# A change to a kernel

A Trainium2 kernel in raw Bass. Each change is traced through the code before it is run; then its result is given, and at the end why.

## The inputs

From the reference program:

~~~python
D_MODEL = 1024
BATCH = 1
SEQ = 256
DEPTH = 2
HEAD_DIM = 64
ROPE_THETA = 500000.0
ROT_DIM = HEAD_DIM // 4
GRID_W = 64
EPS = 1e-6
NEG_INF = -1e30
QBLK = 128
A_HEADS = 3 * D_MODEL // (4 * HEAD_DIM)
A_WIDTH = A_HEADS * HEAD_DIM
A_PATTERNS = ((128, 1), (512, 4), (2048, 16))
B_GROUP_DIM = 64
B_GROUPS = D_MODEL // (4 * B_GROUP_DIM)
B_WIDTH = B_GROUPS * B_GROUP_DIM
B_CHUNK = 128
EVEN_IN = 3 * A_WIDTH + 2 * B_WIDTH
C_HEADS = D_MODEL // (2 * HEAD_DIM)
C_Q_RANK = D_MODEL // 4
C_KV_RANK = D_MODEL // 8
C_NOPE = HEAD_DIM
C_ROPE = HEAD_DIM // 2
C_V = HEAD_DIM
D_HEADS = D_MODEL // (2 * HEAD_DIM)
D_KV_HEADS = 2
D_GROUP = D_HEADS // D_KV_HEADS
D_THETA = 10000.0
ODD_IN = C_Q_RANK + C_KV_RANK + C_ROPE + (D_HEADS + 2 * D_KV_HEADS) * HEAD_DIM
N_EXPERTS = 16
EC_FACTOR = 2
EXPERT_FF = 512
N_Q_HEADS = 8
N_KV_HEADS = 2
GROUP = N_Q_HEADS // N_KV_HEADS
WINDOW = 128
ATTN_BLOCK = WINDOW
Q_WIDTH = N_Q_HEADS * HEAD_DIM
KV_WIDTH = N_KV_HEADS * HEAD_DIM
def setup_inputs(seed=0):
    out = dict(first_inputs(seed))
    for name, value in second_inputs(seed + 1).items():
        if name != "x":
            out[name + "_2"] = value
    return out
def setup_inputs(seed=0):
    import zlib
    import numpy as np
    out = dict(_drawn_inputs(seed))
    spreads = {}
    factors = {'even_gmlp_norm': 2.966,
     'even_b_spatial': 2.881,
     'odd_cq_norm': 8.0,
     'odd_ckv_norm': 8.0,
     'odd_dq_norm': 8.0,
     'odd_dk_norm': 8.0,
     'norm_ffn1_2': 4.677,
     'norm_mix_2': 3.495,
     'norm_ffn2_2': 5.541,
     'attn_sinks_2': 18.126,
     'conv_ln_g_2': 22.343,
     'conv_ln_b_2': 23.126,
     'gate_a_b_2': 51.319,
     'gate_x_b_2': 33.801,
     'norm_final_2': 22.141,
     'conv_b_b_2': 8.0,
     'lru_conv_b_2': 4.944,
     'rel_bias_2': 3.226}
    for name, (base, spread) in spreads.items():
        noise = np.random.default_rng([zlib.crc32(name.encode()), seed]).standard_normal(out[name].shape)
        drawn = base * np.exp(spread * noise) if base else spread * noise
        out[name] = jnp.asarray(drawn.astype(out[name].dtype))
    for name, factor in factors.items():
        out[name] = (out[name] * factor).astype(out[name].dtype)
    return out
~~~

## The kernel

This version passes the check below. Parts that the changes do not touch are left out, as marked.

~~~python
from contextlib import ExitStack
import concourse.bass as bass
import numpy as np
from concourse import mybir
F32 = mybir.dt.float32
F32R = mybir.dt.float32r
ACT = mybir.ActivationFunctionType
ALU = mybir.AluOpType
AX = mybir.AxisListType
P = 128
T = 256
NT = T // P
D = 1024
KD = D // P
SLOT = 4096
# ... lines 16 to 18 left out
E, CAP = 16, 32
GRP = P // CAP
FF = 2816
FT = FF // P
UNITS = 3 * FT
UNIT = SLOT // 4
SPLIT = 4
# ... lines 26 to 29 left out
LW = 4
HELD = ((2, 0), (2, 1), (2, 2), (3, 0))
AHEAD = len(HELD)
STAGES = [("a_in", 6), ("a_out", 2), ("moe0", 3 * E - AHEAD), ("c_in", 3), ("c_up", 1), ("c_out", 2), ("moe1", 3 * E - AHEAD),
          ("ffn0", 17), ("s_in", 4), ("s_out", 2), ("ffn1", 17), ("ffn2", 17), ("r_in", 4), ("r_gate", 1),
          ("r_out", 2), ("ffn3", 17)]
START, N_SLOTS = {}, 0
for _name, _n in STAGES:
    START[_name] = N_SLOTS
    N_SLOTS += _n
PARAMS = [("gains", 10 * KD), ("router", 2 * KD * E), ("gmlp", 256), ("wsT", 4 * P), ("bs", 4), ("cgain", 3),
          ("dgain", 640), ("sinks", 16), ("relb", 8), ("convw", 4 * KW), ("convb", 4), ("lng", 4), ("lnb", 4),
          ("rconvw", KD * LW), ("rconvb", KD), ("gab", KD), ("gxb", KD), ("lam", KD)]
# ... lines 43 to 45 left out
    at, out = 0, {}
# ... lines 47 to 53 left out
def build(nc, stream, ahead, params, consts, buckets, final_rows, x_in, out):
    ctx = ExitStack()
    with ctx:
        def sb(name, shape, dt=F32):
            return ctx.enter_context(nc.sbuf_tensor(name, shape, dt))
        def sem(name):
            return ctx.enter_context(nc.semaphore(name))
        ring = sb("ring", [P, RING, SLOT])
        x = sb("x", [P, NT, D])
        xn_base = nc.sbuf_base
        xn = sb("xn", [P, NT, D])
        hT_base = nc.sbuf_base
        hT = sb("hT", [P, KD, T])
        cat_base = nc.sbuf_base
        cat = sb("cat", [P, NT, D])
        par = sb("par", [P, NPARAM])
        con = sb("con", [P, NCONST])
        work_base = nc.sbuf_base
# ... lines 72 to 77 stand in the diff
        def pc(name):
            return par[:, PCOL[name][0]:PCOL[name][1]]
        def cc(name):
            return con[:, CCOL[name][0]:CCOL[name][1]]
        ident, flip = cc("ident"), cc("flip")
        gains = pc("gains").rearrange("p (n k) -> p n k", k=KD)
        W = work
        def region(at, shape):
            n = int(np.prod(shape))
# ... lines 87 to 91 left out
            return ap
        def part(name, base, at, shape):
            return nc.alloc_sbuf_tensor_at(name, [P] + shape, F32R, offset=base + 4 * at)
        hT_hi = part("hT_hi", hT_base, 0, [KD, T])
# ... lines 96 to 102 stand in the diff
        const_in = sem("const_in")
        params_in = sem("params_in")
        x_loaded = sem("x_loaded")
        slot_in = [sem(f"slot_in{i}") for i in range(RING)]
# ... lines 107 to 122 left out
        dve_step = sem("dve_step")
# ... lines 124 to 154 left out
        unit_used = sem("unit_used")
# ... lines 156 to 158 left out
        wide_done = sem("wide_done")
        wide_act, wide_dve = sem("wide_act"), sem("wide_dve")
        bucket_in = sem("bucket_in")
        spread_done = sem("spread_done")
        spread_ready = sem("spread_ready")
        spread_out = sem("spread_out")
        rows_in = sem("rows_in")
        rec_in = sem("rec_in")
        v_turned = sem("v_turned")
        v_out = sem("v_out")
        silu_done = sem("silu_done")
        tap_done = sem("tap_done")
        conv_done = sem("conv_done")
        conv_turned = sem("conv_turned")
# ... lines 173 to 178 left out
        rec_hi, rec_lo = sem("rec_hi"), sem("rec_lo")
# ... lines 180 to 184 left out
        def slot(n):
            return ring[:, n % RING, :]
        def loaded(eng, n):
            eng.wait_ge(slot_in[n % RING], 16 * (n // RING + 1))
        def used(eng, n):
            eng.wait_ge(slot_used[n % RING], n // RING + 1)
        def release(ins, n):
            ins.then_inc(slot_used[n % RING], 1)
        dve_steps = [0]
        def step(eng, ins):
            ins.then_inc(dve_step, 1)
            dve_steps[0] += 1
            eng.wait_ge(dve_step, dve_steps[0])
        def norm_groups(q):
            groups = []
            for b in range(4):
                pieces = [(xn[:, t, (2 * b + kk) * P:(2 * b + kk + 1) * P], kk * T + t * P, P, P)
                          for kk in range(2) for t in range(NT)]
                outs = [(hT[:, 2 * b + kk, :], (P, kk * T, T), gains[:, q, 2 * b + kk:2 * b + kk + 1])
                        for kk in range(2)]
                groups.append((pieces, outs))
            return groups
        def gated_group():
            pieces = [(uA[:, t, kk * P:(kk + 1) * P], kk * T + t * P, P, P) for kk in range(2) for t in range(NT)]
            return [(pieces, [])]
        def cat_groups(first):
            groups = []
            for b in range(first, 4):
                pieces = [(cat[:, t, (2 * b + kk) * P:(2 * b + kk + 1) * P], kk * T + t * P, P, P)
                          for kk in range(2) for t in range(NT)]
                groups.append((pieces, [(hT[:, 2 * b:2 * b + 2, :].rearrange("p a b -> p (a b)"), (P, 0, 512), None)]))
            return groups
        def pair_groups(blocks, backward=()):
            groups = []
            for i in range(0, len(blocks), 2):
                pieces, outs = [], []
                for kk, (src, rows, dst) in enumerate(blocks[i:i + 2]):
                    pieces += [(src(t), kk * T + (1 - t if i in backward else t) * P, rows, P) for t in range(NT)]
# ... lines 223 to 273 left out
        pad_r = region(2048, (KD, T + LW - 1))
        pad_rf = W[:, 2048:2048 + KD * (T + LW - 1)]
# ... lines 276 to 278 left out
        tnh = region(10264, (KD, T))
        spare = pad_rf[:, 0:2048].rearrange("p (a b) -> p a b", a=KD)
# ... lines 281 to 285 left out
        ybuf = region(12544, (D,))
# ... lines 287 to 298 left out
        TURNS, TURN_AT = [], {}
        for name, groups in (("n0", norm_groups(0)), ("a", A_GROUPS), ("cat_a", gated_group()), ("n1", norm_groups(1)),
                             ("n2", norm_groups(2)), ("c1", C1_GROUPS), ("c2", C2_GROUPS), ("c3", C3_GROUPS),
                             ("n3", norm_groups(3)), ("n4", norm_groups(4)), ("n5", norm_groups(5)),
                             ("s1", S1_GROUPS), ("cat_s", cat_groups(2)), ("n6", norm_groups(6)),
# ... lines 304 to 310 stand in the diff
                signal = turn_lo if name in SPLIT_TURNS else turn_out[g % 2]
                totals[signal.name] = totals.get(signal.name, 0) + 1
                TURN_DONE.append((signal, totals[signal.name]))
        def turn_pe(pe, name, lo=0, hi=None):
            first, end = TURN_AT[name]
            for g in range(first + lo, end if hi is None else first + hi):
                if g >= 4:
                    pe.wait_ge(*TURN_DONE[g - 4])
# ... lines 319 to 325 left out
        def turn_evac(eng, which, name):
            for g in range(*TURN_AT[name]):
# ... lines 328 to 330 left out
                for dst, (rows, at, n), gain in TURNS[g][1]:
                    src = bank[g % 4][0:rows, at:at + n]
                    if which == 0:
                        last = nc.scalar.activation(dst, src, ACT.Copy, scale=1.0 if gain is None else gain)
                    elif gain is None:
# ... lines 336 to 339 left out
        CAT_FROM = {"cat_a": 3, "cat_s": 2}
        def split_evac(eng, which, name, j):
            g = TURN_AT[name][0] + j - CAT_FROM.get(name, 0)
            if which == 0:
                eng.wait_ge(turned, g + 1)
            else:
                eng.wait_ge(turn_hi, TURN_DONE[g][1])
            low = cat_lo if name.startswith("cat") else norm_lo
            for kk in range(2):
                k = 2 * j + kk
                src, high = bank[g % 4][:, kk * T:(kk + 1) * T], hT_hi[:, k, :]
                gain = None if name.startswith("cat") else gains[:, int(name[1:]), k:k + 1]
                if which == 0:
                    last = nc.scalar.activation(high, src, ACT.Copy, scale=1.0 if gain is None else gain)
                elif gain is None:
                    last = nc.vector.tensor_tensor(low[:, k, :], src, high.bitcast(F32), ALU.subtract)
                else:
                    last = nc.vector.scalar_tensor_tensor(low[:, k, :], src, gain, high.bitcast(F32), ALU.mult,
                                                          ALU.subtract)
            last.then_inc(turn_lo if which else turn_hi, 1)
        def turns_out(eng, name):
            first, end = TURN_AT[name]
            for g in range(max(first, end - 2), end):
                eng.wait_ge(*TURN_DONE[g])
# ... lines 364 to 366 left out
            return max(3 * f, 1)
        def down_unit(f):
            return min(3 * f + 4, UNITS - 1)
# ... lines 370 to 376 stand in the diff
            return sum(1 for i in range(u + 1) if not slot_end(name, i))
        FOLLOWS_UNITS = ("ffn1", "ffn2")
        UNIT_BASE, LOW_BASE = {}, {}
        for name in STAGE_UNITS:
            UNIT_BASE[name] = sum(STAGE_UNITS[i] for i in UNIT_BASE)
            LOW_BASE[name] = sum(low_count(i, STAGE_UNITS[i] - 1) for i in LOW_BASE)
# ... lines 383 to 398 stand in the diff
            n = START[name] + u // 4
            v.wait_ge(hi_done, UNIT_BASE[name] + u + 1 + PASS_UNITS * it)
            low = nc.vector.tensor_tensor(low_buf(name, u), raw_unit(name, u), high_buf(name, u).bitcast(F32),
                                          ALU.subtract)
            low.then_inc(slot_used[n % RING] if slot_end(name, u) else lo_done, 1)
        def high_ready(pe, name, u, it=0):
            pe.wait_ge(hi_done, UNIT_BASE[name] + u + 1 + PASS_UNITS * it)
        def low_ready(pe, name, u, it=0):
            n = START[name] + u // 4
            if slot_end(name, u):
                pe.wait_ge(slot_used[n % RING], n // RING + 1 + it)
            else:
                pe.wait_ge(lo_done, LOW_BASE[name] + low_count(name, u) + (PASS_UNITS - RING) * it)
        PROJ, PROJ_AT = [], {}
        SPLIT_PROJ = {"a_in": "n0", "a_out": "cat_a", "c_in": "n2", "c_out": "cat_c", "s_out": "cat_s", "r_out": None}
        TURNED_FROM = {"cat_a": 3, "cat_c": 4, "cat_s": 2}
        def left_ready(pe, name, j):
            turns = SPLIT_PROJ[name]
            if turns is None:
                pe.wait_ge(rec_lo, j + 1)
            elif j < TURNED_FROM.get(turns, 0):
                pe.wait_ge(cat_low, PAIR_AT[turns[-1]] + 2 * j + 2)
            else:
                pe.wait_ge(*TURN_DONE[TURN_AT[turns][0] + j - TURNED_FROM.get(turns, 0)])
        def plain(n, width, last=True):
            w = slot(n).rearrange("p (k n) -> p k n", k=KD)
            return (n, KD, lambda k: w[:, k, 0:width], lambda k, t: hT[:, k, t * P:(t + 1) * P], width, last)
        def up(n, tiles, first, base, stride, width, last):
            return (n, tiles, lambda k: slot(n)[:, base + k * stride:base + k * stride + width],
                    lambda k, t: cT[:, first + k, t * P:(t + 1) * P], width, last)
# ... lines 429 to 431 left out
        n = START["a_in"]
        stage("a_in", [plain(n + c, 512 if c < 5 else 256) for c in range(6)])
        stage("a_out", [plain(START["a_out"] + c, 512) for c in range(2)])
        n = START["c_in"]
        stage("c_in", [plain(n, 416), plain(n + 1, 512), plain(n + 2, 256)])
        n = START["c_up"]
        stage("c_up", [up(n, 2, 0, 0, 768, 512, False), up(n, 2, 0, 512, 768, 256, False),
                       up(n, 1, 2, 1536, 0, 512, False), up(n, 1, 2, 2048, 0, 512, True)])
        stage("c_out", [plain(START["c_out"] + c, 512) for c in range(2)])
        n = START["s_in"]
        stage("s_in", [plain(n + 2, 512), plain(n + 3, 256)])
        stage("s_out", [plain(START["s_out"] + c, 512) for c in range(2)])
        stage("r_out", [plain(START["r_out"] + c, 512) for c in range(2)])
        LAST_ADDS = {PROJ_AT[s][1] - 1 for s in ("a_out", "c_out", "s_out", "r_out")}
# ... lines 446 to 451 left out
        UNCOUNTED = (PROJ_AT["c_in"][0] + 1, PROJ_AT["c_in"][0] + 2)
        def proj_bank(m, t):
            return bank[(4 if split_stage(m) else 0) + 2 * t + m % 2]
        def freed(m, t):
            return sum(1 for i in range(m + 1) if i not in UNCOUNTED and not (i in LAST_ADDS and (t == 1 or split_stage(i)[0] in TAILS)))
        def proj_pe(pe, name):
            for m in range(*PROJ_AT[name]):
                n, tiles, rhs, lhs, width, last_use = PROJ[m]
                loaded(pe, n)
                for t in range(NT):
                    if m >= 2 and m not in (PROJ_AT["c_up"][0], PROJ_AT["c_up"][0] + 1):
                        ge(pe, proj_free[t], freed(m - 2, t))
                    for k in range(tiles):
                        mm = nc.tensor.matmul(proj_bank(m, t)[:, 0:width], lhs(k, t), rhs(k),
                                              start=(k == 0), stop=(k == tiles - 1))
                    if t == 1 and last_use:
                        release(mm, n)
                    else:
                        mm.then_inc(proj_done[t], 1)
# ... lines 471 to 476 stand in the diff
                    if m >= 2:
                        ge(pe, proj_free[t], freed(m - 2, t))
                if m in LAST_ADDS and name in TAILS:
                    for t in range(NT):
                        for j in range(4):
                            u = 4 * (m - first) + j
                            high = high_buf(name, u).rearrange("p (k c) -> p k c", k=2)
                            low = low_buf(name, u).rearrange("p (k c) -> p k c", k=2)
# ... lines 485 to 494 stand in the diff
                                mm.then_inc(unit_used, 1)
                        if t == 0:
                            mm.then_inc(tail_done, 1)
                    continue
                for j in range(4):
                    u = 4 * (m - first) + j
                    high = high_buf(name, u).rearrange("p (k c) -> p k c", k=2)
                    low = low_buf(name, u).rearrange("p (k c) -> p k c", k=2)
                    if m == first:
                        left_ready(pe, name, j)
# ... lines 505 to 518 stand in the diff
                    if after is not None:
                        after(m - first, j)
        def split_proj(eng, which, name, dst=None, midway=None, after=None, among=None, evac=None):
            first, end = PROJ_AT[name]
            part_of = split_low if which else split_high
            for j in range(4):
                if j == 2 and midway is not None:
                    midway()
                if j >= TURNED_FROM.get(SPLIT_PROJ[name], 0):
                    if evac is not None:
                        evac(eng, j)
                    elif name not in ("a_out", "s_out"):
                        split_evac(eng, which, SPLIT_PROJ[name], j)
                if j >= EARLY or name not in STAGE_AFTER.values():
                    part_of(eng, name, j)
            for m in range(first, end):
                if m + 1 < end:
                    for j in range(4):
                        part_of(eng, name, 4 * (m + 1 - first) + j)
                        if among is not None:
                            among(m - first, j)
                if dst is not None and dst(m - first) is not None:
                    proj_copy_one(eng, m, which, dst(m - first))
                if after is not None:
                    after(m - first)
        def proj_out(eng, m, t):
            if split_stage(m):
                name, c = split_stage(m)
                eng.wait_ge(unit_used, UNIT_BASE[name] + 4 * c + 4)
            elif t == 1 and PROJ[m][5]:
                used(eng, PROJ[m][0])
            else:
                eng.wait_ge(proj_done[t], sum(1 for i in range(m + 1)
                                              if not (t == 1 and PROJ[i][5]) and split_stage(i) is None))
        def proj_copy_one(eng, m, t, dst, scalar=None):
            proj_out(eng, m, t)
            src = proj_bank(m, t)[:, 0:PROJ[m][4]]
            if len(dst.shape) == 3:
                src = src.rearrange("p (h c) -> p h c", h=dst.shape[1])
            if t == 0 or scalar:
                nc.scalar.activation(dst, src, ACT.Copy).then_inc(proj_free[t], 1)
# ... lines 560 to 569 left out
        def residual_add(v, name):
            first, end = PROJ_AT[name]
            for m in range(first, end):
                for t in range(NT):
# ... lines 574 to 579 left out
                    add = nc.vector.tensor_tensor(xs, proj_bank(m, t)[:, :], xs, ALU.add)
# ... lines 581 to 586 left out
        TAILS = ["a_out", "c_out", "ffn0", "s_out", "ffn1", "ffn2", "ffn3"]
        PARTS, TAIL_AT, count, tails = {}, {}, 0, 0
        for p, name in ((1, "a_out"), (2, "moe0"), (3, "c_out"), (4, "moe1"), (6, "ffn0"), (7, "s_out"), (8, "ffn1"),
                        (9, "ffn2"), (10, "r_out"), (11, "ffn3")):
# ... lines 591 to 604 left out
                    tails += 3
        PARTS[0] = [X_SOURCE[0]] * 3
        POWERS = {name: i for i, name in enumerate(
            ["n0", "gmlp", "n1", "n2", "latents", "heads_q", "heads_k", "n3", "f0", "n5", "ln", "n6", "n7", "n8", "n9", "f1"])}
# ... lines 609 to 615 stand in the diff
            if STAGE_AFTER.get(name) in FOLLOWS_UNITS:
                for u in range(EARLY):
                    split_high(act, STAGE_AFTER[name], u)
            for i in range(3):
# ... lines 620 to 623 left out
                nc.scalar.activation(scratch[:, 512 * (i % 2):512 * (i % 2) + 512], x[:, t, cols], ACT.Square, scale=D ** -0.5,
                                     accum_out=stat[:, SS + i:SS + i + 1]).then_inc(sq_act, 1)
            if STAGE_AFTER.get(name) not in (None, *FOLLOWS_UNITS):
                act.wait_ge(*X_SOURCE[p])
                split_high(act, STAGE_AFTER[name], 0)
            if name is not None:
                act.wait_ge(power_out, POWERS[name] + 1)
                xn_act(act, RS)
                if STAGE_AFTER.get(name) not in (None, *FOLLOWS_UNITS):
                    split_high(act, STAGE_AFTER[name], 1)
        def xn_act(act, at, src=None):
            for half in range(2):
                cols = slice(512 * half, 512 * half + 512)
                nc.scalar.activation(xn[:, 0, cols], (x[:, 0, :] if src is None else src)[:, cols], ACT.Copy,
                                     scale=stat[:, at:at + 1]).then_inc(xn_done[0], 1)
        def xn_dve(v, at, src=None):
            for half in range(2):
                cols = slice(512 * half, 512 * half + 512)
                nc.vector.tensor_scalar(xn[:, 1, cols], (x[:, 1, :] if src is None else src)[:, cols],
# ... lines 643 to 647 left out
        def norm_root(v, p, name):
            v.wait_ge(*X_SOURCE[p])
            nc.vector.tensor_tensor_reduce(xn[:, 1, 512:1024], x[:, 1, 512:1024], x[:, 1, 512:1024], 1.0 / D, 0.0,
# ... lines 651 to 656 left out
        def norm_dve(v, p, q):
            stage = STAGE_AFTER.get(f"n{q}")
            norm_root(v, p, f"n{q}")
            xn_dve(v, RS)
            if stage is not None and stage not in FOLLOWS_UNITS:
                for u in range(EARLY):
                    split_low(v, stage, u)
            if f"n{q}" not in SPLIT_TURNS:
                turn_evac(v, 1, f"n{q}")
        def ahead_low(v, stage):
            for u in range(EARLY):
                split_low(v, stage, u)
# ... lines 669 to 812 left out
        def probsT_act(act, name, i):
            g = PAIR_AT[name] + i
            ge(act, heads_done, g - 1)
            for hh in range(2):
                act.wait_ge(probs_turned, 2 * g + hh + 1)
                nc.scalar.activation(PROBS_T[name][:, g % 2, hh * 512:(hh + 1) * 512], bank[hh][:, :],
                                     ACT.Copy).then_inc(probsT_done, 1)
        def heads_hi_act(act, name, i):
            g = PAIR_AT[name] + i
            act.wait_ge(heads_done, g + 1)
            nc.scalar.activation(hT_hi[:, i, :], bank[2 + g % 2][:, 0:T], ACT.Copy).then_inc(cat_hi, 1)
# ... lines 824 to 979 left out
        def a_mix_pe(pe):
# ... lines 981 to 997 left out
            def gated_turn():
                turn_pe(pe, "cat_a")
                pe.wait_ge(*TURN_DONE[TURN_AT["cat_a"][0]])
# ... lines 1001 to 1254 left out
        def moe_act(act, l, n0):
# ... lines 1256 to 1263 left out
            def others():
                act.wait_ge(route_pe, s + 4)
                nc.scalar.activation(pcur, bank[0][:, 0:T], ACT.Copy)
                nc.scalar.activation(putT[:, 1, :], bank[0][:, T:2 * T], ACT.Copy).then_inc(route_act, 1)
# ... lines 1268 to 1385 left out
        FFN_TURNS = {"ffn0": "n4", "ffn1": "n6", "ffn2": "n7", "ffn3": "n9"}
        def ffn_pe(pe, i):
            base, name = FT * i, f"ffn{i}"
            turns = TURN_AT[FFN_TURNS[name]][0]
            def hidden(f, u, at, it):
                out = bank[4 + f % 4][:, at:at + T]
                high = high_buf(name, u).rearrange("p (k c) -> p k c", k=KD)
                low = low_buf(name, u).rearrange("p (k c) -> p k c", k=KD)
                high_ready(pe, name, u, it)
                for k in range(KD):
                    if u == 0 and k % 2 == 0:
                        pe.wait_ge(*TURN_DONE[turns + k // 2])
# ... lines 1398 to 1402 left out
                mm.then_inc(unit_used, 1)
            def gate_up(f, it=0):
                if f >= 4:
                    pe.wait_ge(ffn_act, base + f - 3 + PASS * it)
                hidden(f, gate_unit(f), 0, it)
                hidden(f, up_unit(f), T, it)
            def down(f, it=0):
                u = down_unit(f)
                high, low = high_buf(name, u), low_buf(name, u)
                high_ready(pe, name, u, it)
                pe.wait_ge(ffn_act, base + f + 1 + PASS * it)
                if f == FT - 1:
                    low_ready(pe, name, u, it)
                    for i in range(4):
# ... lines 1417 to 1421 left out
                        mm.then_inc(unit_used if i == 3 else tail_done, 1)
# ... lines 1423 to 1435 left out
                mm.then_inc(unit_used, 1)
# ... lines 1437 to 1447 left out
        def ffn_act_engine(act, i):
            base, name = FT * i, f"ffn{i}"
            def tile(f, it=0):
# ... lines 1451 to 1454 left out
                act.wait_ge(unit_used, UNIT_BASE[name] + up_unit(f) + 1 + PASS_UNITS * it)
                if f >= 2:
                    act.wait_ge(ffn_act, base + f - 1 + PASS * it)
# ... lines 1458 to 1467 left out
        def ffn_dve(v, i):
            base, name = FT * i, f"ffn{i}"
            def tile(f, it=0):
# ... lines 1471 to 1474 left out
                v.wait_ge(ffn_silu, base + f + 1 + PASS * it)
                if f >= 2:
                    v.wait_ge(unit_used, UNIT_BASE[name] + down_unit(f - 2) + 1 + PASS_UNITS * it)
# ... lines 1478 to 1480 left out
                v.wait_ge(ffn_product, 2 * (base + f + 1) + 2 * PASS * it)
# ... lines 1482 to 1496 left out
            for i in range(4):
                t, cols = HALVES[i]
                if i == 3:
                    v.wait_ge(unit_used, UNIT_BASE[name] + UNITS)
# ... lines 1501 to 1510 left out
        def s_mix_pe(pe):
            n0 = START["s_in"]
            places = [(n0, 0, P), (n0, 2 * P, 3 * P), (n0 + 1, 0, P), (n0 + 1, 2 * P, 3 * P)]
            for c, (n, av, ag) in enumerate(places):
# ... lines 1515 to 1521 left out
                if c % 2 == 0:
                    mm.then_inc(wide_done, 1)
# ... lines 1524 to 1554 left out
        def s_mix_act(act):
            n0 = START["s_in"]
            def gate(c):
                if c % 2 == 0:
                    act.wait_ge(wide_done, 1 + c // 2)
# ... lines 1560 to 1577 left out
            nc.scalar.activation(vS[:, :, :].rearrange("p a b -> p (a b)"), bank[7][:, 0:T], ACT.Copy).then_inc(v_out, 1)
            turn_evac(act, 0, "s1")
            attend_act(act, "s")
            def conv_silu():
# ... lines 1582 to 1589 left out
                for j in (2, 3):
                    act.wait_ge(silu_done, j - 1)
                    nc.scalar.activation(hT_hi[:, 2 * j:2 * j + 2, :], silu_s[:, 2 * j - 4:2 * j - 2, :],
                                         ACT.Copy).then_inc(turn_hi, 1)
            split_proj(act, 0, "s_out", midway=conv_silu)
        def s_mix_dve(v):
# ... lines 1596 to 1636 left out
            ahead_low(v, "ffn1")
# ... lines 1638 to 1652 left out
        def conv_low(v, j):
            g = TURN_AT["cat_s"][0] + j - 2
            v.wait_ge(turn_hi, TURN_DONE[g][1])
            nc.vector.tensor_tensor(cat_lo[:, 2 * j:2 * j + 2, :], silu_s[:, 2 * j - 4:2 * j - 2, :],
                                    hT_hi[:, 2 * j:2 * j + 2, :].bitcast(F32), ALU.subtract).then_inc(turn_lo, 1)
        gab, gxb, lam = pc("gab"), pc("gxb"), pc("lam")
# ... lines 1659 to 1687 stand in the diff
                    mm = nc.tensor.matmul(bank[4 + h % 4][:, m * T:(m + 1) * T],
                                          slot(n)[:, (m * KD + h) * P:(m * KD + h + 1) * P], rec[:, h, :],
                                          start=True, stop=True)
                if h == KD - 1:
                    release(mm, n)
                else:
                    mm.then_inc(rec_gates, 1)
            for g in range(4, 8):
# ... lines 1696 to 1711 stand in the diff
            for h in range(KD):
                if h == KD - 1:
                    used(act, START["r_gate"])
                else:
                    act.wait_ge(rec_gates, h + 1)
                nc.scalar.activation(dec[:, h, :], bank[4 + h % 4][:, 0:T], ACT.Sigmoid, bias=gab[:, h:h + 1])
                nc.scalar.activation(inp[:, h, :], bank[4 + h % 4][:, T:2 * T], ACT.Sigmoid,
# ... lines 1719 to 1743 stand in the diff
            v.wait_ge(rec_act, 1)
            nc.vector.tensor_scalar(u, e, 1.0, None, ALU.add).then_inc(rec_dve, 1)
            v.wait_ge(rec_dve, 2)
# ... lines 1747 to 1752 left out
            step(v, nc.vector.tensor_tensor(d, d, ln, ALU.mult))
            step(v, nc.vector.tensor_tensor(z, z, e, ALU.mult))
            step(v, nc.vector.tensor_tensor(d, d, z, ALU.add))
            step(v, nc.vector.tensor_scalar(z, lam, 0.0, None, ALU.min))
            step(v, nc.vector.tensor_tensor(z, z, d, ALU.subtract))
            nc.vector.tensor_scalar(stat[:, C8:C8 + 8], z, 8.0, None, ALU.mult)
# ... lines 1759 to 1770 stand in the diff
                    src = pad_r[:, k, j:j + T]
                    if j == 0:
                        tap = nc.vector.tensor_scalar(rec[:, k, :], src, rconvw[:, k, 0:1],
                                                      pc("rconvb")[:, k:k + 1], ALU.mult, ALU.add)
                    else:
                        v.wait_ge(tap_done, base + 2 * (LW - 1) * g + i - 1)
# ... lines 1777 to 1792 stand in the diff
                step(v, nc.vector.tensor_tensor(tnh[:, two, :], tnh[:, two, :], inp[:, two, :], ALU.mult))
                for k in range(2 * j, 2 * j + 2):
                    last = nc.vector.tensor_tensor_scan(rec[:, k, :], dec[:, k, :], tnh[:, k, :], 0.0, ALU.mult, ALU.add)
                step(v, last)
                v.wait_ge(wide_act, 5 + j)
                nc.vector.tensor_tensor(tnh[:, two, :], rec[:, two, :], gate_r[:, two, :], ALU.mult).then_inc(rec_out, 1)
# ... lines 1799 to 1805 stand in the diff
            output_low(0)
            output(1)
            split_low(v, "r_out", 1)
# ... lines 1809 to 1813 left out
            for u in range(2, 8):
                split_low(v, "r_out", u)
            residual_add(v, "r_out")
        block = ctx.enter_context(nc.Block())
        @block.sync
        def _(sp):
# ... lines 1820 to 1852 left out
            marks = [START["moe0"] + RING, START["moe1"] + RING]
# ... lines 1854 to 1857 left out
            refills(marks[0], START["moe1"] + 1)
# ... lines 1859 to 1867 left out
        def _(act):
# ... lines 1869 to 1902 left out
        def _(v):
# ... lines 1904 to 1927 left out
        def _(pool):
# ... lines 1929 to 1939 left out
        def _(pe):
# ... lines 1941 to 1967 left out
def constant_columns():
# ... lines 1969 to 1978 left out
    parts = {
# ... lines 1980 to 1982 left out
        "iota": np.tile(np.arange(CAP), (P, 1)), "half": np.full((P, 32), -0.5),
    }
    return np.concatenate([parts[name].reshape(P, n) for name, n in CONSTS], 1).astype(np.float32)
def bucket_rows():
# ... lines 1987 to 1993 left out
    return np.concatenate([onehot, np.tile(window, (8, 1))], 0)
# ... lines 1995 to 1998 left out
def param_columns(i):
# ... lines 2000 to 2016 left out
    return np.ascontiguousarray(np.concatenate([parts[name].reshape(P, n) for name, n in PARAMS], 1))
def weight_stream(i):
    s = np.zeros((N_SLOTS, P, SLOT), np.float32)
    ahead = np.zeros((2 * AHEAD, P, SLOT), np.float32)
    def put(n, pieces):
        w, at = s[n].reshape(P, KD, 512), 0
        for m in pieces:
            w[:, :, at:at + m.shape[1]] = m.reshape(KD, P, -1).transpose(1, 0, 2)
            at += m.shape[1]
    def wide(name, m):
        for c in range(0, m.shape[1], 512):
            put(START[name] + c // 512, [m[:, c:c + 512]])
    def experts(name, l):
        for e in range(E):
            n = START[name] + 3 * e - sum(1 for at in HELD if at < (e, 0))
# ... lines 2032 to 2036 left out
            for m, w in enumerate((i["moe_w_gate"][l, e], i["moe_w_up"][l, e])):
                for half in range(2):
                    three[half].reshape(P, 4, 2, 512)[:, :, m] = w[512 * half:512 * half + 512].reshape(4, P, 512)\
                        .transpose(1, 0, 2)
            three[2].reshape(P, 4, D)[:] = i["moe_w_down"][l, e].reshape(4, P, D).transpose(1, 0, 2)
    def ffn(name, g, u, d):
        cut = lambda m, f: m[:, f * P:(f + 1) * P].reshape(KD, P, P).transpose(1, 0, 2).reshape(P, UNIT)
# ... lines 2044 to 2047 left out
        for n, m in enumerate(units):
            s[START[name] + n // 4][:, (n % 4) * UNIT:(n % 4 + 1) * UNIT] = m
    wide("a_in", np.roll(i["even_w_in"][0], 512, 1))
    wide("a_out", i["even_w_out"][0])
    experts("moe0", 0)
    w, n = i["odd_w_in"][0], START["c_in"]
# ... lines 2054 to 2056 left out
    n = START["c_up"]
    s[n][:, 0:1536].reshape(P, 2, 768)[:] = i["odd_w_cq_up"][0].reshape(2, P, 768).transpose(1, 0, 2)
    s[n][:, 1536:2560] = i["odd_w_ckv_up"][0].reshape(P, C_HEADS, 2, HD).transpose(0, 2, 1, 3).reshape(P, D)
    wide("c_out", i["odd_w_out"][0])
    experts("moe1", 1)
    ffn("ffn0", i["ffn1_wg_2"][0], i["ffn1_wu_2"][0], i["ffn1_wd_2"][0])
    w, n = i["even_w_in_2"][0], START["s_in"]
    a, g = (lambda c: w[:, 768 + c * P:896 + c * P]), (lambda c: w[:, 1280 + c * P:1408 + c * P])
    put(n, [a(0), g(0), a(1), g(1)])
    put(n + 1, [a(2), g(2), a(3), g(3)])
    put(n + 2, [w[:, 0:512]])
    put(n + 3, [w[:, 512:768]])
# ... lines 2069 to 2075 stand in the diff
    wide("r_out", i["odd_w_out_2"][0])
    ffn("ffn3", i["ffn2_wg_2"][1], i["ffn2_wu_2"][1], i["ffn2_wd_2"][1])
    return s, ahead
def kernel(**inputs):
    import concourse.bacc as bacc
    from concourse.bass_utils import run_bass_kernel_spmd as run
    i = {name: np.asarray(a) for name, a in inputs.items()}
    stream, ahead = weight_stream(i)
    arrays = {
        "stream": stream, "ahead": ahead, "params": param_columns(i), "consts": constant_columns(),
        "buckets": bucket_rows(), "final_rows": np.stack([i["final_norm"], i["norm_final_2"]]),
        "x_in": np.ascontiguousarray(i["x"][0]),
# ... lines 2088 to 2091 left out
    out = nc.dram_tensor("out", (T, D), F32, kind="ExternalOutput").ap()
    build(nc, args["stream"], args["ahead"], args["params"], args["consts"], args["buckets"], args["final_rows"], args["x_in"], out)
    r = run(nc, [arrays], core_ids=[0]).results[0]
    return r["out"].reshape(1, T, D)
~~~

## The check

Each version is built for the chip and then run in the instruction-level simulator with its race detector on. The run must end, and the outputs must be finite and agree with the reference within bounds. A version can fail by a data race, a semaphore race, a deadlock, NaN or inf, wrong values, a read of memory that it has not written, or a refusal by the build. The simulator fills memory that was never written with NaN and refuses most reads of bytes that still belong to an earlier tile.

## Change 1, to the kernel above

~~~diff
--- before.py
+++ after.py
@@ -72,6 +72,7 @@
         work = sb("work", [P, 14848])
         stat = sb("stat", [P, 256])
         ones = sb("ones", [E, T])
+        kept_base = nc.sbuf_base
         kept_slot = sb("kept_slot", [P, SLOT])
         bank = [ctx.enter_context(nc.psum_tensor(f"bank{i}", [P, 512], F32)) for i in range(8)]
         spread = nc.dram_tensor("spread", [8, SPAN], F32)
@@ -96,7 +97,9 @@
         norm_lo, cat_lo = part("norm_lo", cat_base, 0, [KD, T]), part("cat_lo", xn_base, 0, [KD, T])
         act_hi, act_lo = part("act_hi", work_base, 3072, [2, T]), part("act_lo", work_base, 3584, [2, T])
         unit_hi, unit_lo = part("unit_hi", work_base, 5632, [SPLIT, UNIT]), part("unit_lo", work_base, 9728, [SPLIT, UNIT])
-        few_hi, few_lo = part("few_hi", cat_base, 0, [2, UNIT]), part("few_lo", work_base, 12312, [2, UNIT])
+        rec_units = [[part(f"rec_unit{b}_{i}", base, at + i * UNIT, [UNIT]) for i in range(2)]
+                     for b, (base, at) in enumerate(((kept_base, 0), (kept_base, 2 * UNIT), (work_base, 12312)))]
+        rec_left = part("rec_left", work_base, 2048, [KD, T])
         TMP = 14848 - 3072
         PROBS = {"a": region(8704, (3, 2, NT * T)), "c": region(9728, (3, 2, NT * T)), "s": region(TMP, (3, 2, NT * T))}
         PROBS_T = {"a": region(11776, (2, 2 * NT * T)), "s": region(9728, (2, 2 * NT * T)), "c": cat}
@@ -304,7 +307,7 @@
                              ("n7", norm_groups(7)), ("n8", norm_groups(8)), ("n9", norm_groups(9))):
             TURN_AT[name] = (len(TURNS), len(TURNS) + len(groups))
             TURNS += groups
-        SPLIT_TURNS = ("n0", "cat_a", "n2", "n4", "cat_s", "n6", "n7", "n9")
+        SPLIT_TURNS = ("n0", "cat_a", "n2", "n4", "cat_s", "n6", "n7", "n8", "n9")
         TURN_DONE, totals = [], {}
         for name, (first, end) in TURN_AT.items():
             for g in range(first, end):
@@ -370,7 +373,7 @@
         PASS = 8
         PASS_UNITS = 3 * PASS
         STAGE_UNITS = {"a_in": 24, "a_out": 8, "c_in": 12, "c_out": 8, "ffn0": UNITS, "s_out": 8, "ffn1": UNITS,
-                       "ffn2": UNITS, "r_out": 8, "ffn3": UNITS}
+                       "ffn2": UNITS, "r_in": 16, "r_out": 8, "ffn3": UNITS}
         def slot_end(name, u):
             return u % 4 == 3 or u == STAGE_UNITS[name] - 1
         def low_count(name, u):
@@ -383,16 +386,20 @@
         def raw_unit(name, u):
             return slot(START[name] + u // 4)[:, (u % 4) * UNIT:(u % 4 + 1) * UNIT]
         def depth(name):
-            return 2 if name == "r_out" else SPLIT
+            return 3 if name in ("r_in", "r_out") else SPLIT
         def high_buf(name, u):
-            return few_hi[:, u % 2, :] if name == "r_out" else unit_hi[:, (UNIT_BASE[name] + u) % SPLIT, :]
+            if name in ("r_in", "r_out"):
+                return rec_units[(u + (16 if name == "r_out" else 0)) % 3][0][:, :]
+            return unit_hi[:, (UNIT_BASE[name] + u) % SPLIT, :]
         def low_buf(name, u):
-            return few_lo[:, u % 2, :] if name == "r_out" else unit_lo[:, (UNIT_BASE[name] + u) % SPLIT, :]
+            if name in ("r_in", "r_out"):
+                return rec_units[(u + (16 if name == "r_out" else 0)) % 3][1][:, :]
+            return unit_lo[:, (UNIT_BASE[name] + u) % SPLIT, :]
         def split_high(act, name, u, it=0):
             n = START[name] + u // 4
             if u % 4 == 0:
                 act.wait_ge(slot_in[n % RING], 16 * (n // RING + 1) + 16 * it)
-            if u >= depth(name) or name in FOLLOWS_UNITS:
+            if u >= depth(name) or name in FOLLOWS_UNITS or name == "r_out":
                 act.wait_ge(unit_used, UNIT_BASE[name] + u - depth(name) + 1 + PASS_UNITS * it)
             nc.scalar.activation(high_buf(name, u), raw_unit(name, u), ACT.Copy).then_inc(hi_done, 1)
         def split_low(v, name, u, it=0):
@@ -471,6 +478,7 @@
         def split_proj_pe(pe, name, after=None):
             first, end = PROJ_AT[name]
             left_lo = norm_lo if name in ("a_in", "c_in") else cat_lo
+            left_hi = rec_left if name == "r_out" else hT_hi
             for m in range(first, end):
                 width = PROJ[m][4]
                 for t in range(NT):
@@ -485,10 +493,10 @@
                             high_ready(pe, name, u)
                             low_ready(pe, name, u)
                             for kk in range(2):
-                                for left, right in ((hT_hi, high), (left_lo, high), (hT_hi, low)):
+                                for left, right in ((left_hi, high), (left_lo, high), (left_hi, low)):
                                     mm = nc.tensor.matmul(proj_bank(m, t)[:, 0:width],
                                                           left[:, 2 * j + kk, t * P:(t + 1) * P], right[:, kk, 0:width],
-                                                          start=(j == 0 and kk == 0 and right is high and left is hT_hi),
+                                                          start=(j == 0 and kk == 0 and right is high and left is left_hi),
                                                           stop=(j == 3 and kk == 1 and right is low),
                                                           skip_group_check=True)
                             if t == 1:
@@ -505,14 +513,14 @@
                     high_ready(pe, name, u)
                     for kk in range(2):
                         for t in range(NT):
-                            for left in (hT_hi, left_lo):
+                            for left in (left_hi, left_lo):
                                 nc.tensor.matmul(proj_bank(m, t)[:, 0:width], left[:, 2 * j + kk, t * P:(t + 1) * P],
-                                                 high[:, kk, 0:width], start=(j == 0 and kk == 0 and left is hT_hi),
+                                                 high[:, kk, 0:width], start=(j == 0 and kk == 0 and left is left_hi),
                                                  stop=False, skip_group_check=True)
                     low_ready(pe, name, u)
                     for kk in range(2):
                         for t in range(NT):
-                            mm = nc.tensor.matmul(proj_bank(m, t)[:, 0:width], hT_hi[:, 2 * j + kk, t * P:(t + 1) * P],
+                            mm = nc.tensor.matmul(proj_bank(m, t)[:, 0:width], left_hi[:, 2 * j + kk, t * P:(t + 1) * P],
                                                   low[:, kk, 0:width], start=False, stop=(j == 3 and kk == 1),
                                                   skip_group_check=True)
                     mm.then_inc(unit_used, 1)
@@ -609,7 +617,7 @@
         SS, MS, RS = 64, 68, 70
         HALVES = [(0, slice(0, 512)), (1, slice(0, 512)), (0, slice(512, 1024)), (1, slice(512, 1024))]
         SQUARES = [(3 * p, p) if p < 5 else (3 * p + 1, p - 1) for p in range(12)]
-        STAGE_AFTER = {"n2": "c_in", "n4": "ffn0", "n6": "ffn1", "n7": "ffn2", "n9": "ffn3"}
+        STAGE_AFTER = {"n2": "c_in", "n4": "ffn0", "n6": "ffn1", "n7": "ffn2", "n8": "r_in", "n9": "ffn3"}
         EARLY = 2
         def norm_act(act, p, name=None):
             scratch = W[:, 0:1024] if p == 10 else W[:, 13824:14848]
@@ -1659,29 +1667,30 @@
         rconvw = pc("rconvw").rearrange("p (k j) -> p k j", k=KD)
         C8 = 160
         def r_mix_pe(pe):
-            n0 = START["r_in"]
+            turns = TURN_AT["n8"][0]
             def halves(g):
-                n = n0 + g // 2
-                if g % 2 == 0:
-                    loaded(pe, n)
-                if g >= 4:
-                    pe.wait_ge(rec_in, g - 3)
-                w = slot(n).rearrange("p (k c) -> p k c", k=KD)
                 for i in range(2):
-                    col = (g % 2) * 256 + i * P
+                    u, out = 2 * g + i, bank[(g + 4) % 8][:, i * T:(i + 1) * T]
+                    high = high_buf("r_in", u).rearrange("p (k c) -> p k c", k=KD)
+                    low = low_buf("r_in", u).rearrange("p (k c) -> p k c", k=KD)
+                    high_ready(pe, "r_in", u)
                     for k in range(KD):
-                        mm = nc.tensor.matmul(bank[g % 4][:, i * T:(i + 1) * T], w[:, k, col:col + P], hT[:, k, :],
-                                              start=(k == 0), stop=(k == KD - 1))
-                if g % 2:
-                    release(mm, n)
-                else:
-                    mm.then_inc(wide_done, 1)
+                        if u == 0 and k % 2 == 0:
+                            pe.wait_ge(*TURN_DONE[turns + k // 2])
+                        nc.tensor.matmul(out, high[:, k, :], hT_hi[:, k, :], start=(k == 0), stop=False)
+                        nc.tensor.matmul(out, high[:, k, :], norm_lo[:, k, :], start=False, stop=False)
+                    low_ready(pe, "r_in", u)
+                    for k in range(KD):
+                        mm = nc.tensor.matmul(out, low[:, k, :], hT_hi[:, k, :], start=False, stop=(k == KD - 1))
+                    mm.then_inc(unit_used, 1)
             for g in range(4):
                 halves(g)
             n = START["r_gate"]
             loaded(pe, n)
             for h in range(KD):
                 pe.wait_ge(rec_done, h + 1)
+                if h < 4:
+                    pe.wait_ge(rec_in, h + 1)
                 if h >= 4:
                     pe.wait_ge(rec_act, h - 1)
                 for m in range(2):
@@ -1696,16 +1705,23 @@
                 halves(g)
             split_proj_pe(pe, "r_out")
         def r_mix_act(act):
-            n0 = START["r_in"]
+            for j in range(4):
+                split_evac(act, 0, "n8", j)
+            split_high(act, "r_in", 2)
             act.wait_ge(rec_dve, 1)
             nc.scalar.activation(stat[:, 176:184], stat[:, 168:176], ACT.Exp).then_inc(rec_act, 1)
             act.wait_ge(rec_dve, 2)
             nc.scalar.activation(stat[:, 192:200], stat[:, 184:192], ACT.Ln).then_inc(rec_act, 1)
+            split_high(act, "r_in", 3)
+            for g in range(4):
+                act.wait_ge(unit_used, UNIT_BASE["r_in"] + 2 * g + 2)
+                nc.scalar.activation(pad_r[:, 2 * g:2 * g + 2, LW - 1:], bank[4 + g][:, :].rearrange("p (a b) -> p a b", a=2),
+                                     ACT.Copy).then_inc(rec_in, 1)
+                split_high(act, "r_in", 2 * g + 4)
+                if g < 3:
+                    split_high(act, "r_in", 2 * g + 5)
         def r_gelu_act(act, g):
-            if g % 2:
-                used(act, START["r_in"] + 2 + g // 2)
-            else:
-                act.wait_ge(wide_done, 5 + g // 2)
+            act.wait_ge(unit_used, UNIT_BASE["r_in"] + 2 * g + 10)
             nc.scalar.activation(gate_r[:, 2 * g:2 * g + 2, :].rearrange("p a b -> p (a b)"), bank[g][:, :],
                                  ACT.Gelu_apprx_tanh).then_inc(wide_act, 1)
         def r_gates_act(act):
@@ -1719,25 +1735,33 @@
                                      bias=gxb[:, h:h + 1]).then_inc(rec_act, 1)
             act.wait_ge(rec_dve, 3)
             nc.scalar.activation(tnh, dec, ACT.Tanh).then_inc(rec_act, 1)
+            split_high(act, "r_in", 11)
             act.wait_ge(rec_act, 11)
             nc.scalar.activation(dec, dec, ACT.Exp).then_inc(rec_act, 1)
+            split_high(act, "r_in", 12)
             act.wait_ge(rec_act, 12)
             nc.scalar.activation(spare, dec, ACT.Square).then_inc(rec_act, 1)
+            split_high(act, "r_in", 13)
             act.wait_ge(rec_dve, 4)
             nc.scalar.activation(tnh, tnh, ACT.Sqrt, scale=-1.0).then_inc(rec_act, 1)
+            for u in (14, 15):
+                split_high(act, "r_in", u)
             for g in range(3):
                 r_gelu_act(act, g)
-            for j in range(2):
-                split_high(act, "r_out", j)
+            for u in range(2):
+                split_high(act, "r_out", u)
             r_gelu_act(act, 3)
+            split_high(act, "r_out", 2)
             for j in range(4):
                 act.wait_ge(rec_out, j + 1)
-                nc.scalar.activation(hT_hi[:, 2 * j:2 * j + 2, :], tnh[:, 2 * j:2 * j + 2, :], ACT.Copy).then_inc(rec_hi, 1)
-            for u in range(2, 8):
+                nc.scalar.activation(rec_left[:, 2 * j:2 * j + 2, :], tnh[:, 2 * j:2 * j + 2, :], ACT.Copy).then_inc(rec_hi, 1)
+            for u in range(3, 8):
                 split_high(act, "r_out", u)
         def r_mix_dve(v):
-            n0 = START["r_in"]
             v.wait_ge(x_ready, 7)
+            for j in range(4):
+                split_evac(v, 1, "n8", j)
+            split_low(v, "r_in", 2)
             e, u, ln, d, z = stat[:, 176:184], stat[:, 184:192], stat[:, 192:200], stat[:, 200:208], stat[:, 208:216]
             step(v, nc.vector.tensor_scalar(d, lam, -1.0, None, ALU.mult))
             nc.vector.tensor_tensor(stat[:, 168:176], d, lam, ALU.min).then_inc(rec_dve, 1)
@@ -1759,12 +1783,7 @@
             step(v, nc.vector.memset(pad_rf, 0.0))
             base = len(TAPS) - 1
             for g in range(4):
-                if g % 2:
-                    used(v, n0 + g // 2)
-                else:
-                    v.wait_ge(wide_done, 3 + g // 2)
-                nc.vector.tensor_copy(pad_r[:, 2 * g:2 * g + 2, LW - 1:],
-                                      bank[g][:, :].rearrange("p (a b) -> p a b", a=2)).then_inc(rec_in, 1)
+                split_low(v, "r_in", 2 * g + 3)
                 v.wait_ge(rec_in, g + 1)
                 for i in range(2 * LW):
                     j, k = i // 2, 2 * g + i % 2
@@ -1777,16 +1796,21 @@
                         tap = nc.vector.scalar_tensor_tensor(rec[:, k, :], src, rconvw[:, k, j:j + 1], rec[:, k, :],
                                                              ALU.mult, ALU.add)
                     tap.then_inc(rec_done if j == LW - 1 else tap_done, 1)
+                split_low(v, "r_in", 2 * g + 4)
             for k in range(KD):
                 v.wait_ge(rec_act, 3 + k)
                 last = nc.vector.tensor_scalar(dec[:, k, :], dec[:, k, :], stat[:, C8 + k:C8 + k + 1], None, ALU.mult)
             last.then_inc(rec_dve, 1)
             v.wait_ge(rec_done, 8)
             step(v, nc.vector.tensor_tensor(inp, inp, rec, ALU.mult))
+            for u in (11, 12):
+                split_low(v, "r_in", u)
             v.wait_ge(rec_act, 11)
             step(v, nc.vector.tensor_scalar(tnh, tnh, -1.3e-35, None, ALU.min))
             v.wait_ge(rec_act, 13)
             nc.vector.scalar_tensor_tensor(tnh, spare, 1.0, tnh, ALU.add, ALU.mult).then_inc(rec_dve, 1)
+            for u in (13, 14, 15):
+                split_low(v, "r_in", u)
             v.wait_ge(rec_act, 14)
             def output(j):
                 two = slice(2 * j, 2 * j + 2)
@@ -1799,7 +1823,7 @@
             def output_low(j):
                 two = slice(2 * j, 2 * j + 2)
                 v.wait_ge(rec_hi, j + 1)
-                nc.vector.tensor_tensor(cat_lo[:, two, :], tnh[:, two, :], hT_hi[:, two, :].bitcast(F32),
+                nc.vector.tensor_tensor(cat_lo[:, two, :], tnh[:, two, :], rec_left[:, two, :].bitcast(F32),
                                         ALU.subtract).then_inc(rec_lo, 1)
             output(0)
             split_low(v, "r_out", 0)
@@ -2069,7 +2093,10 @@
     wide("s_out", i["even_w_out_2"][0])
     ffn("ffn1", i["ffn2_wg_2"][0], i["ffn2_wu_2"][0], i["ffn2_wd_2"][0])
     ffn("ffn2", i["ffn1_wg_2"][1], i["ffn1_wu_2"][1], i["ffn1_wd_2"][1])
-    wide("r_in", np.roll(i["odd_w_in_2"][0], D, 1))
+    w = np.roll(i["odd_w_in_2"][0], D, 1)
+    for u in range(16):
+        s[START["r_in"] + u // 4][:, (u % 4) * UNIT:(u % 4 + 1) * UNIT] = w[:, u * P:(u + 1) * P].reshape(KD, P, P)\
+            .transpose(1, 0, 2).reshape(P, UNIT)
     n = START["r_gate"]
     s[n][:, 0:1024].reshape(P, KD, P)[:] = i["gate_a_w_2"][0].transpose(1, 0, 2)
     s[n][:, 1024:2048].reshape(P, KD, P)[:] = i["gate_x_w_2"][0].transpose(1, 0, 2)
~~~

### Trace

1. Hunks in order.
 - `kept_base` records where `kept_slot` starts (4096 floats per partition).
 - `few_hi`/`few_lo` go. `rec_units` brings three pairs: kept 0/1024, kept 2048/3072, work 12312/13336. `rec_left` is work 2048..4096.
 - "n8" joins `SPLIT_TURNS`.
 - `STAGE_UNITS` gains "r_in": 16.
 - `depth` is 3 for r_in and r_out, buffers are chosen mod 3, and `split_high` always waits for r_out.
 - `left_hi` replaces `hT_hi` in r_out's projection.
 - `STAGE_AFTER` gains n8.
 - `r_mix_pe` uses split units, in banks 4..7 and then 0..3. The gates also wait on `rec_in`.
 - `r_mix_act` evacuates n8 and the r_in groups, and splits units.
 - `r_mix_dve` loses the pad copies and gains `split_low` calls. `output_low` reads `rec_left`.
 - The host packs r_in by 128-column units.

2. Do the three buffers fit? Kept: 3072 + 1024 = 4096, exactly the slot. Work: 12312 + 2048 = 14360, below 14848. The scratch of n8's norm is W[13824:14848], which overlaps pair 2. It is written by the ACT squares, and ACT afterwards waits on `power_out` and the turns before `split_high(act, "r_in", 2)`, so unit 2 lands later. Units 0 and 1 go to `kept_slot`; its MoE users are in left-out lines, so nothing is concluded about them.

3. Does `rec_left` overwrite something live? Work 2048..4096 is also `pad_r` (2048..4120) and `spare`. ACT writes it after `rec_out`, which `output(j)` increments after `v.wait_ge(rec_act, 14)`. The DVE read of `spare` precedes `rec_dve` 4, on which ACT waits before Sqrt. The taps finished before `rec_done` 8. The reuse is ordered.

4. Unit counts. With B the r_in base, high unit u ≥ 3 waits for B + u - 2, meaning unit u-3 was used. Unit 3 waits B+1, unit 8 waits B+6, unit 15 waits B+13. For r_out the base is B+16: u=0 waits B+14, and its buffer is (0+16)%3 = 1, last held by unit 13, whose use makes the count B+14. For u=2: B+16, unit 15, buffer 0. The counts match. The shift of 16 leaves ffn3's `% SPLIT` index unchanged.

5. Columns. Formerly group g read slot g//2, column (g%2)*256 + i*128, which is global column 256g + 128i. Now u = 2g+i is packed from `w[:, u * P:(u + 1) * P]`, the same column. The (KD, P) view holds 8*128 = 1024 floats, equal to UNIT. Values agree.

6. Banks. Groups 0..3 write banks 4..7 and groups 4..7 write banks 0..3. The n8 turns sit in banks 0..3; group 0 already waited on all four `TURN_DONE` entries, so group 4 cannot overwrite an unread turn. Gate h=0 writes bank 4 after `pe.wait_ge(rec_in, h + 1)`, now incremented by the ACT read of bank 4. Gelu 0 waits B+10, the use of unit 9, the second half of group 4. Gelu 3 waits B+16. These are closed.

7. Do the interleavings deadlock? Trip g=0: ACT needs B+2 (units 0, 1; highs and lows made in the norm code), then unit 4 (B+2) and unit 5 (B+3, with unit 2's low already issued). DVE makes low 3, does taps after `rec_in` 1, then low 4. Trip g=2: high 9 needs unit 6, whose low comes at the end of DVE's g=1. Trip g=3: high 10 needs B+8, with low 7 made at DVE's g=2. High 11 needs unit 8, which PE runs after the gates. The gates need the sigmoids, which precede high 11 on ACT. High 14 needs unit 11, whose low DVE makes after `inp*rec`, with no later ACT dependency. `rec_act` reaches 2+8+1 = 11 at Tanh, 12 at Exp, 13 at Square and 14 at Sqrt. No cycle is visible.

8. The pad copy changed engines; what orders it with the clearing of the pad? Before, DVE ran `step(v, nc.vector.memset(pad_rf, 0.0))`, whose step waits for completion, and only then issued `tensor_copy` into `pad_r`. The memset remains on DVE and covers W[2048:4120], all eight k rows. The write is now ACT's `nc.scalar.activation(pad_r[:, 2 * g:2 * g + 2, LW - 1:], ...)`. `step` increments `dve_step`, and of the printed waits in `r_mix_act` none is on it.

9. Is there an indirect path for g=0? ACT's waits before it are:
 - `rec_dve` 1, incremented after the `min` at the start of the decay calculation;
 - `rec_dve` 2, incremented by `u = e + 1`, still before the memset;
 - B+1 inside `split_high(act, "r_in", 3)`;
 - `act.wait_ge(unit_used, UNIT_BASE["r_in"] + 2 * g + 2)`, which is B+2.

 PE reaches B+2 after highs 0 and 1, lows 0 and 1, and the n8 turns. The lows come from `for u in range(EARLY)` in `norm_dve`; the turns' lows come from `split_evac(v, 1, "n8", j)`. All of these precede the memset on DVE. Low 2 is also before it, and unit 2 is not needed for B+2. Thus no chain runs from the memset to the group 0 write.

10. Does the reverse order exist, the write before the memset? DVE between `rec_dve` 2 and the memset does the visible `d`, `z` and `stat` steps. Any left-out wait there on `rec_act` 2 (the Ln) would order only Ln, not the later pad write. `rec_in` 1 is first waited for after the memset. So the two writes are concurrent: DVE zeroing and ACT filling rows k=0,1 at columns 3 to 258. If the memset lands last, it also zeroes group 0's input to the convolution.

11. Is it confined to g=0? For g=1 ACT waits B+4, so PE needs low 3. That is `split_low(v, "r_in", 2 * g + 3)` at g=0, issued after the memset's completion wait. Groups 1 to 3 are therefore ordered. The taps of g=0 wait `rec_in` 1 and follow the memset on DVE, so only the write-write pair is open.

12. Remaining places. ACT reading PSUM and writing SBUF is legal, as the Trainium skill (PSUM) states in giving ScalarE read access. `output_low` waits `rec_hi` before it reads `rec_left`. `cat_lo` at `xn_base` is written after the n8 turns have read `xn`. No other fault appears in the printed lines.

13. Weighing. The missing order between the DVE memset and ACT's first pad write does not depend on a schedule, since no semaphore chain links them, so the race detector should report overlapping writes there. Wrong values from an erased group 0 are possible, but only on some timings and only at the end. The forecast is a data race on `pad_r`, rows 0 and 1, as the first failure.

Verdict before the run: it fails with a data race (chance of passing: 5 in 100).

### Result

The version failed with a data race.

~~~text
RaceCondition: Single-core race (core 0)
WRITE(work) without proper synchronization with prior op WRITE(work) which is DVE instruction #1341, but this WRITE is only synchronized with DVE instructions through #1329.
Prior Instruction I-4401 : DVE Memset out=[dt.float32@work_set+2048:[[14848, 128], [1, 2072]]] mode=Const constant=0  update:S[dve_step]++1
Current Instruction I-1740 : ACT Activation wait:S[unit_used]>=260 out=[dt.float32@work_set+2051:[[14848, 128], [259, 2], [1, 256]]] in=[dt.float32@bank4_set:[[512, 128], [1, 512]], 0, 1, 0] func=ActivationFunctionType.Copy  update:S[rec_in]++1
~~~

## Trying a fix

Steps 8 to 10 found it: DVE #1341, the Memset of work+2048, is unordered with ACT's first pad write at work+2051, whose `unit_used>=260` reaches DVE only through #1329. Clearing before `rec_dve` 2, already awaited by ACT, supplies the order; groups 1 to 3 inherit it.

~~~diff
--- before.py
+++ after.py
@@ -1767,4 +1767,5 @@
             nc.vector.tensor_tensor(stat[:, 168:176], d, lam, ALU.min).then_inc(rec_dve, 1)
             v.wait_ge(rec_act, 1)
+            step(v, nc.vector.memset(pad_rf, 0.0))
             nc.vector.tensor_scalar(u, e, 1.0, None, ALU.add).then_inc(rec_dve, 1)
             v.wait_ge(rec_dve, 2)
@@ -1781,5 +1782,4 @@
             step(v, nc.vector.tensor_tensor(z, z, d, ALU.subtract))
             nc.vector.tensor_scalar(stat[:, C8:C8 + 8], z, 8.0, None, ALU.mult)
-            step(v, nc.vector.memset(pad_rf, 0.0))
             base = len(TAPS) - 1
             for g in range(4):
~~~

The memset completes before the instruction that raises `rec_dve` to 2, and ACT waits for that count before all four pad writes. No count changes and no wait is added across engines, so no new cycle arises. The memset moves ahead of only the decay steps on `stat`, still after the n8 turns. The remaining risk is a second fault hidden by this one, likely in `kept_slot` or a region defined in left-out lines. Chance of passing: 82 in 100.

The patched version passed the check.

The run confirms that clearing the pad before `rec_dve` 2 cures the fault and that no second fault shows in the simulator; the patched version was not run on a chip. The forecast's worry about `kept_slot` was a guess at left-out lines, and no fault showed there. One sentence before the patch names the wrong wait: the message gives #1329 as the reach of everything that ordered the write, and `rec_dve` 2, which ACT awaited earlier, reaches further along DVE than `unit_used>=260`, which needs only the lows of units 0 and 1 and the n8 turns. All of the change is kept. The patch also adds an order that the cure does not need: ACT's Ln now waits for the memset. A separate semaphore on the memset, awaited just before ACT's loop, would avoid that.

## Why change 1 failed

The rule that decides the case is the Trainium skill's, in its architecture overview: the engines run in parallel and synchronize only through semaphores, so the place of two writes in the source orders nothing across engines. Before the change both writes were DVE instructions, and `step` made DVE wait for the memset's completion before it issued the first copy. A chip would be exposed too: a memset landing last erases group 0's convolution input (not run).

The trace in hindsight. The forecast of the failure was right, and steps 8 to 10 decided it. Recounted: `UNIT_BASE` of r_in is 24+8+12+8+66+8+66+66 = 258, so B+2 is 260; 8 × 259 = 2072 floats from 2048 end at 4120; `rec_act` 2+8+1 = 11 at Tanh holds. Step 9's list of ACT's waits leaves out those on `turned` in `split_evac`; they concern the n8 turns, which precede the memset, so its conclusion stands. Step 11's claim that groups 1 to 3 are ordered holds through low 3. Step 2 left the earlier users of `kept_slot` open because those lines are left out, and step 10 reasoned around a left-out wait. The patched version keeps the three buffer pairs, `rec_left` and the unit schedule, and the simulator found no fault in them.

To carry over. When a write moves to another engine, list every earlier read or write of the same bytes on another engine, such as a clearing memset that stays behind, and follow a semaphore chain from its completion to the moved write, starting with the first loop trip. Later accesses on other engines need a chain from the moved write in the same way.
